# A change to a kernel

A Trainium2 kernel in raw Bass. Each change is traced through the code before it is run; then its result is given, and at the end why.

## The inputs

From the reference program:

~~~python
D_MODEL = 1024
BATCH = 1
SEQ = 512
DEPTH = 2
HEAD_DIM = 64
BLOCK = 128
A_Q_HEADS = 8
A_KV_HEADS = 2
A_WINDOW = 128
B_Q_HEADS = 8
B_KV_HEADS = 2
CMP_LEN = 32
CMP_STRIDE = 16
CMP_HIDDEN = 128
SLC_LEN = 64
N_SLC = 16
N_LOCAL_SLC = 2
B_WINDOW = 512
D_FF = 2816
CONV_WIDTH = 3
ROPE_THETA = 10000.0
EPS = 1e-6
TINY = 1e-30
A_WIDTH = A_Q_HEADS * HEAD_DIM
A_KV_WIDTH = A_KV_HEADS * HEAD_DIM
B_WIDTH = B_Q_HEADS * HEAD_DIM
B_KV_WIDTH = B_KV_HEADS * HEAD_DIM
N_NSA_GATES = 3 * B_Q_HEADS
IN_SIZES = (A_WIDTH, A_KV_WIDTH, A_KV_WIDTH,
            B_WIDTH, B_KV_WIDTH, B_KV_WIDTH, B_KV_WIDTH, B_KV_WIDTH, B_KV_WIDTH, B_KV_WIDTH,
            N_NSA_GATES, D_MODEL, D_MODEL)
IN_COLS = sum(IN_SIZES)
N_A_LAYERS = DEPTH // 2
N_B_LAYERS = DEPTH - N_A_LAYERS
DN_HEADS = 8
DN_HEAD_DIM = D_MODEL // DN_HEADS
DN_WIDTH = DN_HEADS * DN_HEAD_DIM
CONV_K = 4
DN_CHUNK = 64
DA_HEADS = 8
DA_HEAD_DIM = D_MODEL // (2 * DA_HEADS)
DA_V_DIM = 2 * DA_HEAD_DIM
Q_BLOCK = 128
def setup_inputs(seed=0):
    out = dict(first_inputs(seed))
    for name, value in second_inputs(seed + 1).items():
        if name != "x":
            out[name + "_2"] = value
    return out
def setup_inputs(seed=0):
    import zlib
    import numpy as np
    out = dict(_drawn_inputs(seed))
    spreads = {}
    factors = {'cmp_b1': 3.075,
     'ffn_conv_b': 3.242,
     'a_norm_w_2': 6.255,
     'b_lambda_2': 7.12,
     'b_subln_w_2': 6.424}
    for name, (base, spread) in spreads.items():
        noise = np.random.default_rng([zlib.crc32(name.encode()), seed]).standard_normal(out[name].shape)
        drawn = base * np.exp(spread * noise) if base else spread * noise
        out[name] = __import__('jax').numpy.asarray(drawn.astype(out[name].dtype))
    for name, factor in factors.items():
        out[name] = (out[name] * factor).astype(out[name].dtype)
    return out
~~~

## The kernel

This version passes the check below. Parts that the changes do not touch are left out, as marked.

~~~python
from contextlib import ExitStack, contextmanager
import math
import numpy as np
import concourse.bass as bass
from concourse import mybir
F32 = mybir.dt.float32
I32 = mybir.dt.int32
U32 = mybir.dt.uint32
F32R = mybir.dt.float32r
ALU = mybir.AluOpType
ACT = mybir.ActivationFunctionType
AX = mybir.AxisListType.X
P = 128
T = 512
NT = T // P
D = 1024
KD = D // P
LAYERS = 2
HD = 64
R = 8
HIGHS = 2
# ... lines 22 to 29 left out
SCALE = HD ** -0.5
# ... lines 31 to 34 left out
PAD = FIRST_SLOTS - LAYERS * sum(S_LAYER)
# ... lines 36 to 69 left out
class Sequence:
    def __init__(self, eng, settled, old, new, *channels):
        self.eng, self.settled, self.old, self.new = eng, settled, old, new
# ... lines 73 to 79 left out
    def step(self, mark=None, ch=None, inc=1):
        ch = ch or self.chief
        self.n[ch] = self.n.get(ch, 0) + inc
        if mark:
            self.new.marks[self.tag + mark] = {ch: (self.n[ch], [name for name, _ in self.loops])}
        return inc
# ... lines 86 to 88 left out
    def value(self, ch, n, loops, back=None):
# ... lines 90 to 105 left out
    def at(self, mark, of=None, back=None, first=False):
        counts = self.old.marks.get(self.tag + mark) or self.old.marks.get(mark)
        if counts is None:
            return 1
        ch = of or next(iter(counts))
        n, loops = counts[ch]
        return self.value(ch, n, [] if first else loops, back)
    def so_far(self, ch=None):
        ch = ch or self.chief
        return self.value(ch, self.n[ch], [name for name, _ in self.loops])
    def following(self, ch, plus=1):
# ... lines 117 to 135 left out
        for ch, n in self.n.items():
# ... lines 137 to 139 left out
    def count_of(self, tile, low, high):
        self.eng.sem_inc(self.settled, 1)
        return self.eng.value_load(tile, min_val=low, max_val=high)
def build(nc, ins, out, old, new):
    ctx = ExitStack()
    with ctx:
        def sb(name, shape, dt=F32):
            return ctx.enter_context(nc.sbuf_tensor(name, shape, dt))
        def semaphore(name):
            return ctx.enter_context(nc.semaphore(name))
        pe_done, act_done, dve_done, pool_done = (semaphore(n) for n in ("pe_done", "act_done", "dve_done", "pool_done"))
        slot_used = semaphore("slot_used")
        weights_cast, weights_split = semaphore("weights_cast"), semaphore("weights_split")
        settled = semaphore("settled")
        const_in, positions_in, gains_in, small_in, result_out = (
            semaphore(n) for n in ("const_in", "positions_in", "gains_in", "small_in", "result_out"))
        x_in = [semaphore(f"x_in{k}") for k in range(KD)]
        rows_gathered, rows_scattered, rows_written = (
            [semaphore(f"{n}{i}") for i in range(2)] for n in ("rows_gathered", "rows_scattered", "rows_written"))
        rows_back = [semaphore(f"rows_back{t}") for t in range(NT)]
        slot_in = [semaphore(f"slot_in{r}") for r in range(R)]
        expert_in = [[semaphore(f"expert_in{m}_{p}") for p in range(SLOTS_JOB)] for m in range(2)]
        (expert_used, expert_cast, expert_split, rows_turned, rows_high, rows_low, gate_silu, hidden_made,
         hidden_turned, hidden_high, hidden_low, output_out, gather_number, scatter_number) = (
            [semaphore(f"{n}{m}") for m in range(2)]
# ... lines 165 to 167 left out
        psum = ctx.enter_context(nc.psum_tensor("psum", [P, 8, 512], F32))
        const = sb("const", [P, CC_COLS])
        def cc(name):
            return const[:, CC[name][0]:CC[name][1]]
        ident, ones, perm = cc("ident"), cc("ones"), cc("perm")
# ... lines 173 to 188 left out
        ring_r = nc.alloc_sbuf_tensor_at("ring_rounded", [P, R * D], F32R, offset=nc.sbuf_base - 4 * R * D) \
            .rearrange("p (a c) -> p a c", a=R)
        x = sb("x", [P, KD, T])
        ARENA = 37464
        arena = sb("arena", [P, ARENA])
        arena_start = nc.sbuf_base - 4 * ARENA
        def rounded(name, part):
            tiles, cols = part.shape[1:]
            twin = nc.alloc_sbuf_tensor_at(name, [P, tiles * cols], F32R, offset=arena_start + 4 * part.offset)
            return twin.rearrange("p (a c) -> p a c", a=tiles)
        used = [0]
        def take(*dims):
# ... lines 201 to 204 left out
            part = arena[:, start:start + n]
            if len(dims) > 1:
                letters = "abcd"[:len(dims)]
                part = part.rearrange(f"p ({' '.join(letters)}) -> p {' '.join(letters)}",
# ... lines 209 to 216 left out
        sq = sigb
# ... lines 218 to 226 left out
        cosT, sinT, rs = take(T), take(T), take(T)
# ... lines 228 to 246 left out
        highs = rounded("highs", arena[:, ARENA - HIGHS * D:].rearrange("p (a c) -> p a c", a=HIGHS))
# ... lines 248 to 257 left out
        def two_highs(name, part):
            both_ = rounded(name, part.rearrange("p (a b) t -> p a (b t)", b=2))
            return [both_[:, i, :] for i in range(2)]
# ... lines 261 to 284 left out
        xh = rounded("x_part0", take(KD, T))
        xl = [rounded(f"x_low{k}", (take(T) if k < 4 else z_slot(k)).unsqueeze(1))[:, 0] for k in range(KD)]
        late = arena[:, late_start:late_start + 8 * T].rearrange("p (a t) -> p a t", t=T)
        kd_b, vb_b, X_b = ([take(T), late[:, 2 * n], late[:, 2 * n + 1]] for n in range(3))
        K_b, T1_b, tg_b = ([take(T) for _ in range(n)] for n in (3, 2, 2))
        lt_b, M_b = ([take(T), late[:, 6 + n]] for n in range(2))
        K0_b, dm_b, osq_b = (take(T) for _ in range(3))
# ... lines 292 to 295 left out
        zo_high = [rounded(f"zo_high{g}", q_of(g).unsqueeze(1))[:, 0] for g in range(DH)]
        zo_low = [rounded(f"zo_low{g}", z_of(g).unsqueeze(1))[:, 0] for g in range(DH)]
# ... lines 298 to 306 left out
        assert used[0] <= ARENA - HIGHS * D
        used[0] = 0
        sq3 = take(KD, T)
        kda = take(KD, T)
        vda = take(NT, D)
        qda = take(KD, T)
        oda = take(KD, T)
        osq = take(KD, T)
        xlow3 = take(KD, T)
        pda = take(6, T)
        ptd = take(2, T)
        rs3 = take(T)
# ... lines 319 to 326 stand in the diff
        sq4 = ehigh[:, 0:4].rearrange("p a (b t) -> p (a b) t", t=T)
        htm = ehigh[:, 4:8]
        yt = ehigh[:, 8:12]
        y2 = ew[:, 0:8].rearrange("p (a b) c -> p a b c", b=2)
        rs4 = ew[:, 8, 0:T]
        lg = take(NT, 36)
        rt_all = take(6 * NT, 32)
        rt = [rt_all[:, NT * i:NT * i + NT] for i in range(6)]
        rc = take(24, NT)
# ... lines 336 to 351 left out
        ew_r, ehigh_r = ([rounded(f"{name}_r{p}", part[:, p:p + 1])[:, 0] for p in range(SLOTS_JOB)]
                         for name, part in (("ew", ew), ("ehigh", ehigh)))
        xT_high_r, xT_low_r, hT_high_r, hT_low_r = (rounded(n, v) for n, v in (
# ... lines 355 to 360 left out
        CHAIN = [(j, kind, qt, [k for k in (qt - 1, qt) if k >= 0] if kind == "A" else list(range(qt + 1)))
                 for j in range(4) for qt in range(NT) for kind in ("A", "cmp", "slc", "win")]
        NP = len(CHAIN)
        KEYS = {"A": 0, "slc": 1, "win": 2}
        def bank_of_tile(r):
            return r if r < 5 else (r - 5) % 4
        def bank_before(r):
            return r - 5 if r < 9 else r - 4
        LAST_PAIR_LAST = (0, 1, 2, 4, 5, 6, 3, 7)
# ... lines 370 to 382 stand in the diff
            _, kind, _, kts = CHAIN[p]
            return NC if kind == "cmp" else P * len(kts)
        @blk.sync
        def _(sp):
            seq = Sequence(sp, settled, old, new, "dma_const", "dma_pos", "dma_gains", "dma_x", "dma_out", "dma_small")
            apart = SM["gains"][1]
            sp.dma_start(small[:, 0:apart], ins["small"][0][:, 0:apart]).then_inc(gains_in, 16)
            for k in range(KD):
                sp.dma_start(x[:, k, :], ins["xT"][:, k, :]).then_inc(x_in[k], 16)
# ... lines 392 to 399 left out
            for r in range(4, R):
# ... lines 401 to 403 left out
            def used(turn, r):
                sp.wait_ge(slot_used, turn * R + (r + 1))
            def fill(i0, i1):
                with sp.Fori(i0, i1) as i:
                    for r in range(R):
                        used(i, r)
                        sp.dma_start(ring[:, r, :], wstream[bass.ds(i * R + r, 1)]
                                     .rearrange("o p n -> (o p) n")).then_inc(slot_in[r], 16)
            def fill_experts(m):
# ... lines 413 to 423 left out
                first = expert(0)
# ... lines 425 to 456 left out
        def _(pool):
            seq = Sequence(pool, settled, old, new, "pool", "dma_g0", "dma_g1", "dma_y0", "dma_y1")
            pool.sem_inc(pool_done, seq.step(inc=16))
# ... lines 460 to 512 left out
            def at(table):
                return bass.IndirectOffsetOnAxis(ap=table, axis=0)
            for m in ("m0", "m1"):
                pool.wait_ge(dve_done, seq.at(f"{m}.start"))
                pool.sem_inc(settled, 1)
# ... lines 518 to 524 left out
                pool.wait_ge(slot_used, seq.at(f"{m}.ex.begin.pe", of="slot"))
# ... lines 526 to 530 left out
                def number(dst, table, job, numbered):
                    pool.sem_inc(settled, 1)
                    pool.tensor_copy(dst.bitcast(I32), table[:, bass.ds(job, 1)].bitcast(I32)).then_inc(numbered, 1)
                    pool.wait_ge(numbered, job + 1)
                    pool.sem_inc(settled, 1)
# ... lines 536 to 541 left out
                def scatter(job):
                    number(sidx, idx, job, scatter_number[mi])
                    pool.wait_ge(output_out[mi], job + 2)
                    pool.sem_inc(settled, 1)
# ... lines 546 to 565 left out
        def _(pe):
            seq = Sequence(pe, settled, old, new, "pe", "slot", "split_pe")
            pe.sem_inc(pe_done, seq.step(inc=64))
            pe.sem_inc(slot_used, seq.step(ch="slot", inc=R))
# ... lines 570 to 575 left out
            def slot():
# ... lines 577 to 579 left out
            def weights():
                c = seq.n["slot"]
                pe.wait_ge(weights_split, seq.following("split_pe"))
                seq.step(ch="split_pe")
                return highs[:, c % HIGHS, :], ring_r[:, c % R, :]
            def product(acc, lhs, rhs, start, stop):
                pe.matmul(acc, lhs[0], rhs[0], start=start, stop=False)
                pe.matmul(acc, lhs[0], rhs[1], start=False, stop=False)
                return pe.matmul(acc, lhs[1], rhs[0], start=False, stop=stop)
            def tile(stage, r, src, drained=act_done, first=None):
                if r >= 4:
                    pe.wait_ge(drained, seq.at(f"{stage}.d{r - 4}"))
                w = [v.rearrange("p (k c) -> p k c", c=P) for v in weights()]
                for k in range(KD):
                    if r == 0 and first:
                        pe.wait_ge(dve_done, seq.at(f"{first}.lo{k}"))
                    mm = product(psum[:, r % 4, :], [v[:, k, :] for v in w],
                                 [v[:, k, :] for v in src], k == 0, k == KD - 1)
                mm.then_inc(slot_used, seq.step(f"{stage}.t{r}", ch="slot"))
# ... lines 599 to 638 left out
            def idle_products(n, bank):
                for _ in range(n):
                    pe.matmul(psum[:, bank, :], ones, const[:, 0:512], start=True, stop=True)
# ... lines 642 to 676 left out
            for l in range(LAYERS):
              with seq.layer(l):
# ... lines 679 to 744 left out
                def turn(p):
                    _, kind, qt, kts = CHAIN[p]
# ... lines 747 to 757 left out
                def weigh(p):
                    j, kind, qt, kts = CHAIN[p]
                    cols_out = slice(0, P) if kind == "A" else slice(P, 2 * P)
                    first, last = kind in ("A", "cmp"), kind in ("A", "win")
# ... lines 762 to 997 left out
            for r in range(8):
# ... lines 999 to 1005 left out
                for k in range(KD):
                    if r == 0:
                        pe.wait_ge(dve_done, seq.at(f"zo.lo{k}"))
                    mm = product(psum[:, WO_BANK[r % 4], :], [v[:, k, :] for v in w], [zo_high[k], zo_low[k]],
                                 k == 0, k == KD - 1)
                mm.then_inc(slot_used, seq.step(f"wo.t{r}", ch="slot"))
            layer_norm_sums("l0", sq2, total2, (7, 1))
            def experts(m, xsrc):
# ... lines 1014 to 1016 left out
                for k in range(KD):
# ... lines 1018 to 1022 left out
                    if k == 3:
                        pe.matmul(psum[:, 5, NT:NT + 36], ones, bias_rows[:, int(m[1]), :], start=True, stop=True)
                        pe.wait_ge(act_done, seq.at(f"{stage}.rs"))
# ... lines 1026 to 1147 left out
            pe.sem_inc(settled, 1)
# ... lines 1149 to 1152 left out
            def scores2(u):
                hd_, qt = u // 4, u % 4
                if qt == 0:
                    pe.wait_ge(act_done, seq.at(f"qk.d{2 * hd_ + 1}"))
                if u >= 2:
                    pe.wait_ge(act_done, seq.at(f"a{u - 2}.e"))
                for s_ in range(2):
                    dims = slice(HD * s_, HD * s_ + HD)
                    pe.matmul(psum[:, 2 * (u % 2) + s_, 0:(qt + 1) * P], qda[dims, hd_, qt * P:(qt + 1) * P],
                              kda[dims, hd_, 0:(qt + 1) * P], start=True, stop=True) \
                        .then_inc(pe_done, seq.step(f"a{u}.S"))
            for r in range(2 * FIRST_HEADS):
# ... lines 1165 to 1172 left out
                w = [v.rearrange("p (k c) -> p k c", c=P) for v in weights()]
                for k in range(KD):
                    mm = product(psum[:, bank_of[r], :], [v[:, k, :] for v in w], [v[:, k, :] for v in x_parts],
                                 k == 0, k == KD - 1)
                mm.then_inc(slot_used, seq.step(f"qk.t{r}", ch="slot"))
            fill_weights = []
            def fill_step(i):
                n, k = i // KD, i % KD
                if k == 0:
                    pe.wait_ge(act_done, seq.at(f"qk.d{2 * FIRST_HEADS + n - 2}"))
                    fill_weights[:] = [v.rearrange("p (k c) -> p k c", c=P) for v in weights()]
                mm = product(psum[:, (5, 7)[n % 2], :], [v[:, k, :] for v in fill_weights],
                             [v[:, k, :] for v in x_parts], k == 0, k == KD - 1)
                if k == KD - 1:
                    mm.then_inc(slot_used, seq.step(f"qk.t{2 * FIRST_HEADS + n}", ch="slot"))
            def turn2(u):
                pe.wait_ge(dve_done, seq.at(f"a{u}.p"))
                if u:
                    pe.wait_ge(act_done, seq.at(f"a{u - 1}.t"))
                for i in range(u % 4 + 1):
                    mm = pe.transpose(psum[:, 4, i * P:(i + 1) * P], pda[:, 2 * (u % 3), i * P:(i + 1) * P], ident)
                mm.then_inc(pe_done, seq.step(f"a{u}.T"))
            def weigh2(u):
# ... lines 1196 to 1211 stand in the diff
                    scores2(u + 2)
                steps = list(range(done, done + FILL[u]))
                done += FILL[u]
# ... lines 1215 to 1232 stand in the diff
        def _(act):
            seq = Sequence(act, settled, old, new, "act", "dma_h0", "dma_h1", "dma_b0", "dma_b1", "dma_b2", "dma_b3", "cast", "stream_act")
            seq.step(ch="stream_act", inc=R)
            act.sem_inc(act_done, seq.step(inc=64))
            for mi in range(2):
                act.sem_inc(output_out[mi], 1)
            def meet(stage):
                seq.note(f"{stage}.begin.act")
                act.wait_ge(act_done, seq.so_far())
                act.wait_ge(pe_done, seq.at(f"{stage}.begin.pe"))
                act.wait_ge(slot_used, seq.at(f"{stage}.begin.pe", of="slot"))
                act.wait_ge(dve_done, seq.at(f"{stage}.begin.dve"))
            def cast_weights(passed_over=0):
                r, value = seq.arrival("stream_act")
                act.wait_ge(slot_in[r], value)
                act.wait_ge(slot_used, seq.following("stream_act", -1 - passed_over))
                act.activation(highs[:, r % HIGHS, :], ring[:, r, :], ACT.Copy) \
                    .then_inc(weights_cast, seq.step(ch="cast"))
                seq.step(ch="stream_act")
            def high(stage, k, dst, src):
                act.wait_ge(dve_done, seq.at(f"{stage}.h{k}"))
                act.activation(dst[:, k, :], src[:, k, :], ACT.Copy) \
                    .then_inc(act_done, seq.step(f"{stage}.hi{k}"))
            def highs_of(stage, dst, src):
                for k in range(KD):
                    act.activation(dst[:, k, :], src[:, k, :], ACT.Copy) \
                        .then_inc(act_done, seq.step(f"{stage}.hi{k}"))
            def logs_and_exponentials():
                act.preload_act_table_set("natural_log_exp_and_others")
            def first_weights(high):
                for dst in high:
                    r, value = seq.arrival("stream_act")
                    act.wait_ge(slot_in[r], value)
                    act.activation(dst, ring[:, r, :], ACT.Copy) \
                        .then_inc(weights_cast, seq.step(ch="cast"))
                    seq.step(ch="stream_act")
            def highs_and_squares(stage, arrived, gain):
                for k in range(KD):
                    arrived(k)
                    act.activation(oab8_r[:, k, :], x[:, k, :], ACT.Copy, scale=gain[:, k:k + 1]) \
                        .then_inc(act_done, seq.step(f"{stage}.hi{k}"))
                    act.activation(sq[:, k, :], x[:, k, :], ACT.Square).then_inc(act_done, seq.step(f"{stage}.sq{k}"))
            def rstd(stage, div=D, eps="eps", bank=7):
                act.wait_ge(pe_done, seq.at(f"{stage}.ss"))
                act.activation(rs, psum[:, bank, :], ACT.Ln, bias=cc(eps), scale=1.0 / div) \
                    .then_inc(act_done, seq.step(f"{stage}.ln"))
                act.wait_ge(act_done, seq.so_far())
                act.activation(rs, rs, ACT.Exp, scale=-0.5).then_inc(act_done, seq.step(f"{stage}.rs"))
# ... lines 1281 to 1283 left out
            for l in range(LAYERS):
              with seq.layer(l):
# ... lines 1286 to 1301 left out
                for r in range(2, NFM):
# ... lines 1303 to 1308 left out
                    if r == 3:
                        act.wait_ge(pe_done, seq.at("n1.cols"))
                        act.activation(token_rs, psum[:, 7, 0:NT], ACT.Copy).then_inc(act_done, seq.step())
# ... lines 1312 to 1319 left out
                for kv in range(2):
                    act.wait_ge(slot_used, seq.at(f"cmp.u{kv}"))
                    act.activation(hid[:, kv, :], psum[:, 1 + kv, 0:2 * NC], ACT.Gelu_apprx_tanh,
                                        bias=sm("b1")[:, kv:kv + 1]).then_inc(act_done, seq.step(f"cmp.hid{kv}"))
# ... lines 1324 to 1332 left out
                def exps(p):
                    j, kind, _, _ = CHAIN[p]
# ... lines 1335 to 1337 left out
                    for g in range(2):
# ... lines 1339 to 1342 left out
                        act.activation(pbuf[:, u, 0:width(p)], psum[:, u, 0:width(p)], ACT.Exp, bias=c[:, 1, :],
                                       scale=SCALE, accum_out=c[:, 2, :]).then_inc(act_done, seq.step(f"h{p}.e"))
                def evict(p):
# ... lines 1346 to 1353 left out
                    act.activation(dst, src, ACT.Copy).then_inc(act_done, seq.step(f"h{p}.t"))
                def heads_out(q):
                    j, _, qt, _ = CHAIN[4 * q + 3]
# ... lines 1357 to 1362 left out
                act.wait_ge(slot_used, seq.at("tm.s3"))
                for t in (3, 0, 1, 2):
                    act.activation(values[:, :, t, :], psum[:, 4 + t, 0:3 * P].rearrange("p (b c) -> p b c", b=3), ACT.Copy,
                                   scale=token_rs[:, t:t + 1]).then_inc(act_done, seq.step())
                    act.activation(gate[:, t, :], psum[:, 4 + t, GATE_C:TM_COLS], ACT.Exp, scale=minus_token_rs[:, t:t + 1]) \
                        .then_inc(act_done, seq.step(f"tm.e{t}"))
                for p in range(0, NP, 2):
# ... lines 1370 to 1377 left out
                    if p % 4 == 2:
                        n = p // 4
                        act.wait_ge(slot_used, seq.at(f"gates.t{n}"))
# ... lines 1381 to 1385 left out
                for k in LAST_PAIR_LAST:
# ... lines 1387 to 1391 left out
                    act.activation(oab8_r[:, k, :], outs[:, k // 4, k % 4, :], ACT.Copy) \
                        .then_inc(act_done, seq.step(f"oab.hi{k}"))
# ... lines 1394 to 1405 left out
                for r in range(8):
                    act.wait_ge(slot_used, seq.at(f"out.t{r}"))
                    act.activation(oab8[:, r, :], psum[:, r % 4, :], ACT.Square) \
                        .then_inc(act_done, seq.step(f"n2.sq{r}"))
                    if r == 0:
                        logs_and_exponentials()
                    act.activation(y[:, r, :], psum[:, r % 4, :], ACT.Copy).then_inc(act_done, seq.step(f"out.d{r}"))
# ... lines 1413 to 1416 left out
                    if r == 6:
                        first_weights(up_high[2:4])
                        cast_weights(4)
                rstd("n2")
                cast_weights(4)
# ... lines 1422 to 1427 left out
                def high_g(k):
                    act.wait_ge(dve_done, seq.at(f"up.f{k}"))
                    act.activation(g_high(k), g_ff[:, k, :], ACT.Copy) \
                        .then_inc(act_done, seq.step(f"down.hi{k}"))
                for r in range(2, 2 * PAIRS):
                    if r == 3 or r >= 5:
                        cast_weights()
# ... lines 1435 to 1439 left out
                act.wait_ge(slot_used, seq.at(f"up.t{2 * PAIRS - 1}"))
                for k in range(PAIRS):
                    if k + HIGHS < PAIRS:
                        cast_weights()
                    for n in LATE_HIGHS[k]:
                        if n >= EARLY + 8:
                            act.wait_ge(slot_used, seq.at(f"down.t{n - EARLY - 8}"))
                        high_g(n)
                    if k == PAIRS - HIGHS - 2:
                        logs_and_exponentials()
                passed = PAD if l == LAYERS - 1 else 0
                seq.step(ch="stream_act", inc=passed)
                first_weights(next_high)
                if l + 1 < LAYERS:
                    cast_weights(4)
                for c in (7, 0, 1, 2, 3, 4, 5, 6):
                    if c == 6:
                        act.wait_ge(slot_used, seq.at(f"down.t{PAIRS - 1}"))
                    else:
# ... lines 1459 to 1468 stand in the diff
            def layer_norm(stage, which, sq_, rs_, banks=(7, 6)):
                for k in range(KD):
                    act.wait_ge(dve_done, seq.at(f"{stage}.c{k}"))
                    act.activation(sq_[:, k, :], x[:, k, :], ACT.Square) \
                        .then_inc(act_done, seq.step(f"{stage}.sq{k}"))
                act.wait_ge(pe_done, seq.at(f"{stage}.ss"))
                act.activation(rs_, psum[:, banks[1], :], ACT.Ln, bias=cc("lneps"), scale=1.0 / D) \
                    .then_inc(act_done, seq.step())
                act.wait_ge(act_done, seq.so_far())
                act.activation(rs_, rs_, ACT.Exp, scale=-0.5).then_inc(act_done, seq.step(f"{stage}.rs"))
                for k in range(KD):
                    if k == 4 and stage in ROUTED:
                        act.wait_ge(pe_done, seq.at(f"{ROUTED[stage]}.rc"))
                        act.activation(s2("ab")[:, 0:NT + 36], psum[:, 5, 0:NT + 36], ACT.Copy)                             .then_inc(act_done, seq.step(f"{stage}.rc"))
                    act.wait_ge(dve_done, seq.at(f"{stage}.n{k}"))
                    act.activation(x[:, k, :], x[:, k, :], ACT.Identity, bias=norm_rows[:, 2 * which + 1, k:k + 1],
                                   scale=norm_rows[:, 2 * which, k:k + 1]).then_inc(act_done, seq.step(f"{stage}.x{k}"))
# ... lines 1486 to 1489 left out
            for k in range(KD):
                act.wait_ge(dve_done, seq.at(f"L{LAYERS - 1}.n4.x{k}"))
                act.activation(xh[:, k, :], x[:, k, :], ACT.Copy).then_inc(act_done, seq.step(f"xdn.hi{k}"))
            def decay_terms():
# ... lines 1494 to 1499 left out
                act.activation(sc[:, 3, 0:8], s2("alog"), ACT.Exp).then_inc(act_done, seq.step())
                act.wait_ge(dve_done, seq.at("ab.abs"))
                act.activation(sc[:, 2, :], sc[:, 1, :], ACT.Exp, scale=-1.0).then_inc(act_done, seq.step())
                act.wait_ge(act_done, seq.so_far())
                act.activation(sc[:, 2, :], sc[:, 2, :], ACT.Ln, bias=cc("one")).then_inc(act_done, seq.step("ab.sp"))
            act.wait_ge(dve_done, seq.at("dn.zeros"))
            def dn_out(n):
                act.wait_ge(slot_used, seq.at(f"dn.t{n}"))
                if n >= 24:
                    act.activation(z_of(n - 24), psum[:, DN_BANK[n], :], ACT.Copy).then_inc(act_done, seq.step(f"dn.d{n}"))
# ... lines 1510 to 1524 left out
            def norm_square(m):
# ... lines 1526 to 1528 left out
                act.activation(norm_sq[m % 4], (q_of, k_of)[m % 2](m // 2), ACT.Square) \
                    .then_inc(act_done, seq.step(f"nq{m}.sq"))
            def norm_scale(which):
                logs_and_exponentials()
                for m in which:
                    act.wait_ge(pe_done, seq.at(f"nq{m}.ss"))
                    act.activation(norm_sq[m % 4], psum[:, norm_bank(m), :], ACT.Ln, bias=cc("eps")) \
                        .then_inc(act_done, seq.step(f"nq{m}.ln"))
                act.wait_ge(act_done, seq.so_far())
                for m in which:
                    act.activation(norm_sq[m % 4], norm_sq[m % 4], ACT.Exp, scale=-0.5) \
                        .then_inc(act_done, seq.step(f"nq{m}.rs"))
            for n in range(24):
# ... lines 1542 to 1548 left out
                if n >= 6 and n % 6 < 2:
                    first = 4 * (n // 6 - 1) + 2 * (n % 6)
                    norm_square(first)
                    norm_square(first + 1)
                if n == 6:
                    act.wait_ge(pe_done, seq.at("ab.gc"))
                    act.activation(bg[:, GC, :], psum[:, 5, 0:32], ACT.Copy).then_inc(act_done, seq.step("ab.gcc"))
                    act.activation(bg[:, EL, :], psum[:, 5, 32:64], ACT.Exp).then_inc(act_done, seq.step("ab.el"))
                    act.activation(sc[:, 4, :], psum[:, 5, 0:32], ACT.Exp).then_inc(act_done, seq.step("ab.egc"))
                    act.wait_ge(dve_done, seq.at("ab.dif"))
                    act.activation(bg[:, EKD, :], sc[:, 5, :], ACT.Exp).then_inc(act_done, seq.step("ab.ekd"))
            def row_exp(g):
# ... lines 1561 to 1563 left out
                act.activation(eg_b, psum[:, 6, :], ACT.Exp).then_inc(act_done, seq.step(f"d{g}.egb"))
            def decay(g):
                act.wait_ge(dve_done, seq.at(f"d{g}.masked"))
                act.activation(dm_b, dm_b, ACT.Exp).then_inc(act_done, seq.step(f"d{g}.dec"))
            def level_out(g, lev):
# ... lines 1569 to 1571 left out
                act.activation(T1_b[lev % 2], psum[:, 0, :], ACT.Copy).then_inc(act_done, seq.step(f"d{g}.Ts{lev}"))
            def new_values(g, t):
# ... lines 1574 to 1576 left out
                act.activation(vn_b, psum[:, 3, 0:P], ACT.Copy).then_inc(act_done, seq.step(f"d{g}.vn{t}"))
            def out_square(g):
                act.wait_ge(pe_done, seq.at(f"d{g}.o{NT - 1}"))
                act.activation(osq_b, psum[:, 4 + g % 2, :], ACT.Square).then_inc(act_done, seq.step(f"d{g}.osq"))
            def out_log(g):
# ... lines 1582 to 1584 left out
                act.activation(osq_b, psum[:, 1, :], ACT.Ln, bias=cc("eps"), scale=1.0 / P) \
                    .then_inc(act_done, seq.step(f"d{g}.ln"))
            def out_scale(g):
                act.wait_ge(act_done, seq.at(f"d{g}.ln"))
                act.activation(osq_b, osq_b, ACT.Exp, scale=-0.5).then_inc(act_done, seq.step(f"d{g}.ors"))
            def zo_hi(g):
                act.wait_ge(dve_done, seq.at(f"d{g}.z"))
                act.activation(zo_high[g], z_of(g), ACT.Copy).then_inc(act_done, seq.step(f"zo.hi{g}"))
# ... lines 1593 to 1645 left out
            def experts(m, which):
# ... lines 1647 to 1661 left out
                act.activation(rc[:, 9, :], rc[:, 8, :], ACT.Exp).then_inc(act_done, seq.step(f"{m}.e2"))
# ... lines 1663 to 1667 left out
                def cast(p, landed):
                    act.wait_ge(expert_in[mi][p], landed)
                    act.activation(ehigh_r[p], ew[:, p, :], ACT.Copy).then_inc(expert_cast[mi], 1)
                def rows_out(job):
                    act.wait_ge(rows_turned[mi], job + 1)
                    act.activation(xT_high_r.rearrange("p k c -> p (k c)"), psum[:, 0:2, :].rearrange("p b c -> p (b c)"),
                                   ACT.Copy).then_inc(rows_high[mi], 1)
# ... lines 1675 to 1713 left out
                for t in range(NT):
                    act.wait_ge(dve_done, seq.at(f"{m}.yt{t}"))
                    act.activation(sq4[:, 0:2, :].rearrange("p a t -> p (a t)"), yt[:, t, :], ACT.Copy,
# ... lines 1717 to 1720 left out
                layer_norm(m, which, sq4, rs4, (7, 1))
            experts("m0", 1)
            act.sem_inc(settled, 1)
            for half in range(2):
                for _ in range(4):
                    cast_weights()
                act.wait_ge(slot_used, seq.at(f"vda{half}.s3"))
                for t in range(NT):
                    act.activation(vda[:, t, 512 * half:512 * half + 512], psum[:, 4 * half + t, :], ACT.Copy) \
# ... lines 1730 to 1732 left out
            def qk_out(r):
                bank = bank_of[r] if r < 2 * FIRST_HEADS else (5, 7)[r % 2]
                dst, hd_ = QK_TILES[r]
                act.wait_ge(slot_used, seq.at(f"qk.t{r}"))
                act.activation(dst[:, hd_, :], psum[:, bank, :], ACT.Copy).then_inc(act_done, seq.step(f"qk.d{r}"))
                cast_weights()
# ... lines 1739 to 1741 left out
            act.wait_ge(dve_done, seq.at("lam.s"))
            act.activation(lam[:, 132:134], lam[:, 130:132], ACT.Exp).then_inc(act_done, seq.step("lam.e"))
            def exps2(u):
# ... lines 1745 to 1747 left out
                    act.wait_ge(pe_done, seq.at(f"a{u - 3}.T"))
                c = dcols[:, u % 4, :]
                for s_ in range(2):
                    act.activation(pda[:, 2 * (u % 3) + s_, 0:w], psum[:, 2 * (u % 2) + s_, 0:w], ACT.Exp,
                                   bias=c[:, 2 + s_:3 + s_], scale=SCALE, accum_out=c[:, 4 + s_:5 + s_]) \
                        .then_inc(act_done, seq.step(f"a{u}.e"))
            def head_out(hd_):
                act.wait_ge(pe_done, seq.at(f"a{4 * hd_ + 3}.o"))
# ... lines 1756 to 1766 stand in the diff
            for u in range(NU):
                if 1 < u + 1 < NU:
                    exps2(u + 1)
                w = (u % 4 + 1) * P
                act.wait_ge(pe_done, seq.at(f"a{u}.T"))
                if u >= 2:
                    act.wait_ge(pe_done, seq.at(f"a{u - 2}.o"))
# ... lines 1774 to 1793 stand in the diff
        def _(dve):
            seq = Sequence(dve, settled, old, new, "dve", "split", "stream_dve")
            seq.step(ch="stream_dve", inc=R)
            dve.sem_inc(dve_done, seq.step(inc=64))
            def split_weights(n, of=None):
                for i in range(n):
                    c = seq.n["stream_dve"]
                    high = highs[:, c % HIGHS, :] if of is None else of[i]
                    dve.wait_ge(weights_cast, seq.following("split"))
                    dve.tensor_tensor(ring_r[:, c % R, :], ring[:, c % R, :], high.bitcast(F32), ALU.subtract).then_inc(weights_split, seq.step(ch="split"))
                    seq.step(ch="stream_dve")
            def meet(stage):
# ... lines 1806 to 1808 left out
                dve.wait_ge(slot_used, seq.at(f"{stage}.begin.pe", of="slot"))
                dve.wait_ge(act_done, seq.at(f"{stage}.begin.act"))
            def low(stage, k, dst, src, hi):
                dve.wait_ge(act_done, seq.at(f"{stage}.hi{k}"))
                dve.tensor_tensor(dst[:, k, :], src[:, k, :], hi[:, k, :].bitcast(F32), ALU.subtract) \
                    .then_inc(dve_done, seq.step(f"{stage}.lo{k}"))
            def low_of(stage, k, gain):
                dve.wait_ge(act_done, seq.at(f"{stage}.hi{k}"))
                dve.scalar_tensor_tensor(h_r[:, k, :], x[:, k, :], gain[:, k:k + 1], oab8_r[:, k, :].bitcast(F32),
                                         ALU.mult, ALU.subtract).then_inc(dve_done, seq.step(f"{stage}.lo{k}"))
            def residual_and_lows(stage, dst, src, gain, low_k):
                dve.wait_ge(act_done, seq.at(f"{stage}.rs"))
                for k in range(KD + 2):
                    if k < KD:
                        dve.scalar_tensor_tensor(dst[:, k, :], src(k), gain[:, k:k + 1], rs, ALU.mult, ALU.mult) \
# ... lines 1824 to 1830 left out
            def sum_of_squares(stage, src, order=range(KD), which=None):
                for n, k in enumerate(order):
                    if which is not None and n not in which:
                        continue
                    dve.wait_ge(act_done, seq.at(f"{stage}.sq{k}"))
# ... lines 1836 to 1841 left out
            def add_up(acc, src, k, first=0):
                if k == first + 1:
                    dve.tensor_tensor(acc, src(first), src(k), ALU.add).then_inc(dve_done, seq.step())
# ... lines 1845 to 1847 left out
            def make_angles():
# ... lines 1849 to 1853 left out
                dve.tensor_scalar(ang, pf, cc("invf"), None, ALU.mult).then_inc(dve_done, seq.step())
# ... lines 1855 to 1859 left out
                dve.tensor_scalar(turns, turns, MAGIC, None, ALU.subtract).then_inc(dve_done, seq.step())
# ... lines 1861 to 1883 left out
            for l in range(LAYERS):
              with seq.layer(l):
# ... lines 1886 to 1914 left out
                dve.wait_ge(act_done, seq.at("n1.rs"))
                for r in range(NFM):
                    dve.wait_ge(slot_used, seq.at(f"fm.t{r}"))
# ... lines 1918 to 1935 left out
                def maxima(p):
                    j, kind, qt, _ = CHAIN[p]
# ... lines 1938 to 1962 left out
                def normalise(p):
                    j, kind, qt, _ = CHAIN[p]
# ... lines 1965 to 2048 left out
                for r in range(2 * PAIRS):
                    pair, half = r // 2, r % 2
# ... lines 2051 to 2077 left out
                passed = PAD if l == LAYERS - 1 else 0
# ... lines 2079 to 2129 left out
            def step(*args, mark=None, op=None):
                op(*args).then_inc(dve_done, seq.step(mark))
                dve.wait_ge(dve_done, seq.so_far())
# ... lines 2133 to 2316 left out
            def add_mix(stage, r, ps):
                dve.scalar_tensor_tensor(x[:, r, :], x[:, r, :], ALPHA, ps, ALU.mult, ALU.add) \
                    .then_inc(dve_done, seq.step(f"{stage}.r{r}"))
# ... lines 2320 to 2340 left out
            def experts(m):
# ... lines 2342 to 2445 left out
                def split(p, value):
                    dve.wait_ge(expert_cast[mi], value)
                    TT(ew_r[p], ew[:, p, :], ehigh_r[p].bitcast(F32), ALU.subtract).then_inc(expert_split[mi], 1)
                def rows_rest(job):
                    dve.wait_ge(rows_high[mi], job + 1)
                    TT(xT_low_r.rearrange("p k c -> p (k c)"), psum[:, 0:2, :].rearrange("p b c -> p (b c)"),
                       xT_high_r.rearrange("p k c -> p (k c)").bitcast(F32), ALU.subtract).then_inc(rows_low[mi], 1)
# ... lines 2453 to 2455 left out
                def hidden_rest(job):
                    dve.wait_ge(hidden_high[mi], job + 1)
                    TT(hT_low_r.rearrange("p f c -> p (f c)"), psum[:, 6, :],
                       hT_high_r.rearrange("p f c -> p (f c)").bitcast(F32), ALU.subtract).then_inc(hidden_low[mi], 1)
# ... lines 2460 to 2494 left out
                if m == "m0":
                    split_weights(2)
# ... lines 2497 to 2499 left out
            lp = s2("lam").rearrange("p (a b d) -> p a b d", a=2, b=2)
            step(lam[:, 0:128].rearrange("p (a d) -> p a d", a=2), lp[:, :, 0, :], lp[:, :, 1, :], ALU.mult,
                 op=dve.tensor_tensor)
            dve.tensor_reduce(lam[:, 130:132], lam[:, 0:128].rearrange("p (a d) -> p a d", a=2), AX, ALU.add) \
                .then_inc(dve_done, seq.step("lam.s"))
            split_weights(7 + 2 * FIRST_HEADS)
            dve.wait_ge(act_done, seq.at("lam.e"))
            step(lam[:, 134:135], lam[:, 133:134], lam[:, 132:133], ALU.subtract, op=dve.tensor_tensor)
            step(lam[:, 134:135], lam[:, 134:135], -LAM_INIT, None, ALU.add, op=dve.tensor_scalar)
            step(lam[:, 135:136], s2("subln"), 1.0 - LAM_INIT, None, ALU.mult, op=dve.tensor_scalar)
            def maxima2(u):
# ... lines 2511 to 2514 left out
                dve.tensor_tensor(banks[:, :, w - P:w], banks[:, :, w - P:w], rows(cc("causal"), 2), ALU.add) \
# ... lines 2516 to 2521 left out
            def combine(u):
                w = (u % 4 + 1) * P
                dve.wait_ge(act_done, seq.at(f"a{u}.e"))
                c = dcols[:, u % 4, :]
                p0, p1 = pda[:, 2 * (u % 3), 0:w], pda[:, 2 * (u % 3) + 1, 0:w]
                dve.reciprocal(c[:, 6:8], c[:, 4:6]).then_inc(dve_done, seq.step())
                dve.wait_ge(dve_done, seq.so_far())
                dve.tensor_tensor(c[:, 8:9], c[:, 7:8], lam[:, 134:135], ALU.mult) \
                    .then_inc(dve_done, seq.step())
                dve.tensor_scalar(p0, p0, c[:, 6:7], None, ALU.mult).then_inc(dve_done, seq.step())
# ... lines 2532 to 2537 stand in the diff
            for u in range(NU):
                if 1 < u + 1 < NU:
# ... lines 2540 to 2556 stand in the diff
                if r < KD - 1:
                    add_up(total3, lambda k: x[:, k, :], r)
                    seq.note("l1.acc")
            layer_norm("l1", rs3)
            experts("m1")
def constants():
    c = np.zeros((P, CC_COLS), np.float32)
    def put(name, a):
        c[:, CC[name][0]:CC[name][1]] = a
    i = np.arange(P)
    put("ident", np.eye(P))
    put("ones", np.ones((P, P)))
# ... lines 2569 to 2591 left out
    put("eps", EPS)
# ... lines 2593 to 2613 left out
def lay_out(a):
# ... lines 2615 to 2624 left out
        slots.append(by_token(np.concatenate([va, vsb, vwb, gn], axis=1)))
# ... lines 2626 to 2628 left out
        slots.append(np.concatenate([ba, bb], axis=2))
# ... lines 2630 to 2667 left out
    ln = np.stack([a[n][l] for l in range(LAYERS) for n in ("ln_mix_g_2", "ln_mix_b_2", "ln_ffn_g_2", "ln_ffn_b_2")])
# ... lines 2669 to 2691 left out
    for _ in range(3):
# ... lines 2693 to 2702 left out
~~~

## The check

Each version is built for the chip and then run in the instruction-level simulator with its race detector on. The run must end, and the outputs must be finite and agree with the reference within bounds. A version can fail by a data race, a semaphore race, a deadlock, NaN or inf, wrong values, a read of memory that it has not written, or a refusal by the build. The simulator fills memory that was never written with NaN and refuses most reads of bytes that still belong to an earlier tile.

## Change 1, to the kernel above

~~~diff
--- before.py
+++ after.py
@@ -319,8 +319,11 @@
         total3 = pda[:, 0]
         lam = take(160)
         dcols = take(4, 16)
-        sq3_r, oda_r, kda_r, xlow3_r = (rounded(n, v) for n, v in (
-            ("sq3_r", sq3), ("oda_r", oda), ("kda_r", kda), ("xlow3_r", xlow3)))
+        sq3_r, xlow3_r = (rounded(n, v) for n, v in (
+            ("sq3_r", sq3), ("xlow3_r", xlow3)))
+        kda_r, oda_r = ([rounded(f"{name}_r{k}", part[:, k:k + 1])[:, 0] for k in range(KD)]
+                        for name, part in (("kda", kda), ("oda", oda)))
+        wo2_high = two_highs("wo2_high", sq3[:, 0:4])
         used[0] = 0
         ew = take(SLOTS_JOB, D)
         ehigh = take(SLOTS_JOB, D)
@@ -370,13 +373,14 @@
         NU = 8 * NT
         FIRST_HEADS = 3
         QK_TILES = [(dst, hd) for hd in range(8) for dst in (kda, qda)]
-        FILL = [4 if u < 8 else 3 for u in range(24)] + [0] * 8
+        FILL = [4 if u % 5 == 0 and u < 25 else 3 if u < 25 else 0 for u in range(32)]
         FILL_DONE = {}
         for _u in range(NU):
             for _i in range(sum(FILL[:_u]), sum(FILL[:_u + 1])):
                 if _i % KD == KD - 1:
                     FILL_DONE.setdefault(_u, []).append(_i // KD)
-        SUMS = [(0, 0), (1, 1), (2, 5), (3, 7), (4, 2), (5, 3), (6, 4), (7, 6)]
+        WO2_BANK = [5, 7, 0, 1, 2, 3, 5, 4]
+        WO2_EARLY = {u: [(0, u - 25), (1, u - 25)] for u in range(25, 31)}
         TURNS = [(QA + j, fm[:, QA + j]) for j in range(4)] + [(KA, keys_r[:, 0])] \
             + [(QB + j, turned_q[:, j]) for j in range(4)] + [(KS, keys_r[:, 1]), (KW, keys_r[:, 2])]
         def width(p):
@@ -1196,16 +1200,29 @@
                 hd_, qt = u // 4, u % 4
                 pe.wait_ge(act_done, seq.at(f"a{u}.t"))
                 if qt == 0 and hd_:
-                    pe.wait_ge(act_done, seq.at(f"dan.in{hd_ - 1}"))
+                    pe.wait_ge(act_done, seq.at(f"dan.ln{hd_ - 1}"))
                 for i in range(qt + 1):
                     mm = pe.matmul(psum[:, 6, qt * P:(qt + 1) * P], vda[:, i, hd_ * P:(hd_ + 1) * P],
                                    ptd[:, u % 2, i * P:(i + 1) * P], start=(i == 0), stop=(i == qt))
                 mm.then_inc(pe_done, seq.step(f"a{u}.o"))
-            def sums_of(which):
-                for hd_, bank in which:
-                    pe.wait_ge(act_done, seq.at(f"dan.sq{hd_}"))
-                    pe.matmul(psum[:, bank, :], ones, osq[:, hd_, :], start=True, stop=True) \
-                        .then_inc(pe_done, seq.step(f"dan.ss{hd_}"))
+            def head_sum(hd_):
+                pe.wait_ge(act_done, seq.at(f"dan.in{hd_}"))
+                pe.matmul(psum[:, 6, :], ones, osq[:, hd_, :], start=True, stop=True) \
+                    .then_inc(pe_done, seq.step(f"dan.ss{hd_}"))
+            wo2_weights = []
+            def wo2_begin(high):
+                c = seq.n["slot"] + len(wo2_weights)
+                for i in range(2):
+                    seq.step(ch="split_pe")
+                pe.wait_ge(weights_split, seq.so_far("split_pe"))
+                for i in range(2):
+                    pair = (highs[:, (c + i) % HIGHS, :] if high is None else high[i], ring_r[:, (c + i) % R, :])
+                    wo2_weights.append([v.rearrange("p (k c) -> p k c", c=P) for v in pair])
+            def wo2_step(r, k):
+                pe.wait_ge(dve_done, seq.at(f"oo.lo{k}"))
+                pe.sem_inc(settled, 1)
+                return product(psum[:, WO2_BANK[r], :], [v[:, k, :] for v in wo2_weights[r]],
+                               [kda_r[k], oda_r[k]], k == 0, k == KD - 1)
             done = 0
             for u in range(NU):
                 if u + 2 < NU:
@@ -1215,18 +1232,32 @@
                 for i in steps[:-1]:
                     fill_step(i)
                 turn2(u)
+                if u % 4 == 1 and u > 4:
+                    head_sum(u // 4 - 1)
                 for i in steps[-1:]:
                     fill_step(i)
                 if u:
                     weigh2(u - 1)
-            sums_of(SUMS[:4])
             weigh2(NU - 1)
-            sums_of(SUMS[4:])
-            pe.wait_ge(act_done, seq.at("dan.rs0"))
-            idle_products(6, 4)
+            head_sum(7)
+            wo2_begin(None)
+            wo2_begin(wo2_high)
+            for k in range(8):
+                for r in range(4):
+                    mm = wo2_step(r, k)
+                    if k == KD - 1:
+                        mm.then_inc(slot_used, seq.step(f"wo2.t{r}", ch="slot"))
             pe.sem_inc(settled, 1)
-            for r in range(8):
-                tile("wo2", r, (kda_r, oda_r), drained=dve_done, first="oo")
+            for r in range(4, 8):
+                if r == 4:
+                    pe.wait_ge(act_done, seq.at(f"a{NU - 1}.e"))
+                if r == 6:
+                    pe.wait_ge(dve_done, seq.at("wo2.d0"))
+                w = [v.rearrange("p (k c) -> p k c", c=P) for v in weights()]
+                for k in range(KD):
+                    mm = product(psum[:, WO2_BANK[r], :], [v[:, k, :] for v in w],
+                                 [kda_r[k], oda_r[k]], k == 0, k == KD - 1)
+                mm.then_inc(slot_used, seq.step(f"wo2.t{r}", ch="slot"))
             layer_norm_sums("l1", sq3, total3)
             experts("m1", x)
         @blk.scalar
@@ -1459,10 +1490,10 @@
                         act.wait_ge(pe_done, seq.at(f"down.c{c}"))
                     act.activation(sq[:, c, :], psum[:, c, :], ACT.Square) \
                         .then_inc(act_done, seq.step(f"n4.sq{c}"))
+                if l + 1 == LAYERS:
+                    cast_weights(4 + passed)
                 rstd("n4")
                 cast_weights(4 + passed)
-                if l + 1 == LAYERS:
-                    cast_weights(4 + passed)
             def da_high(k):
                 act.wait_ge(act_done, seq.at(f"m0.x{k}"))
                 act.activation(sq3_r[:, k, :], x[:, k, :], ACT.Copy).then_inc(act_done, seq.step(f"xda.hi{k}"))
@@ -1756,11 +1787,17 @@
                 act.activation(oda[:, hd_, :], psum[:, 6, :], ACT.Copy).then_inc(act_done, seq.step())
                 act.activation(osq[:, hd_, :], psum[:, 6, :], ACT.Square).then_inc(act_done, seq.step(f"dan.sq{hd_}"))
                 seq.note(f"dan.in{hd_}")
-            def logs_of(which):
-                for hd_, bank in which:
-                    act.wait_ge(pe_done, seq.at(f"dan.ss{hd_}"))
-                    act.activation(osq[:, hd_, :], psum[:, bank, :], ACT.Ln, bias=cc("eps"), scale=1.0 / P) \
-                        .then_inc(act_done, seq.step())
+            def head_log(hd_):
+                act.wait_ge(pe_done, seq.at(f"dan.ss{hd_}"))
+                act.activation(osq[:, hd_, :], psum[:, 6, :], ACT.Ln, bias=cc("eps"), scale=1.0 / P) \
+                    .then_inc(act_done, seq.step(f"dan.ln{hd_}"))
+            def head_exp(hd_):
+                act.wait_ge(act_done, seq.at(f"dan.ln{hd_}"))
+                act.activation(osq[:, hd_, :], osq[:, hd_, :], ACT.Exp, scale=-0.5) \
+                    .then_inc(act_done, seq.step(f"dan.rs{hd_}"))
+            def head_high(hd_):
+                act.wait_ge(dve_done, seq.at(f"dan.o{hd_}"))
+                act.activation(kda_r[hd_], oda[:, hd_, :], ACT.Copy).then_inc(act_done, seq.step(f"oo.hi{hd_}"))
             exps2(0)
             exps2(1)
             qk_out(2 * FIRST_HEADS - 1)
@@ -1774,20 +1811,25 @@
                 act.activation(ptd[:, u % 2, 0:w], psum[:, 4, 0:w], ACT.Copy).then_inc(act_done, seq.step(f"a{u}.t"))
                 if u and u % 4 == 0:
                     head_out(u // 4 - 1)
+                if u > 4 and u % 4 == 1:
+                    head_log(u // 4 - 1)
+                if u > 4 and u % 4 == 2:
+                    head_exp(u // 4 - 1)
+                if u > 8 and u % 4 == 0:
+                    head_high(u // 4 - 2)
                 for n in FILL_DONE.get(u, ()):
                     qk_out(2 * FIRST_HEADS + n)
-            logs_of(SUMS[:4])
+                if u == 25:
+                    first_weights(wo2_high)
             head_out(7)
-            logs_of(SUMS[4:])
-            act.wait_ge(act_done, seq.so_far())
-            for hd_ in range(8):
-                act.activation(osq[:, hd_, :], osq[:, hd_, :], ACT.Exp, scale=-0.5) \
-                    .then_inc(act_done, seq.step(f"dan.rs{hd_}"))
-            for k in range(KD):
-                act.wait_ge(dve_done, seq.at(f"dan.o{k}"))
-                act.activation(kda_r[:, k, :], oda[:, k, :], ACT.Copy).then_inc(act_done, seq.step(f"oo.hi{k}"))
-            for _ in range(8 - HIGHS):
-                cast_weights()
+            head_high(6)
+            head_log(7)
+            head_exp(7)
+            head_high(7)
+            cast_weights(2)
+            cast_weights(2)
+            cast_weights()
+            cast_weights()
             layer_norm("l1", 2, sq3, rs3)
             experts("m1", 3)
         @blk.vector
@@ -2532,6 +2574,14 @@
                 dve.wait_ge(dve_done, seq.so_far())
                 dve.scalar_tensor_tensor(p0, p1, c[:, 8:9], p0, ALU.mult, ALU.add) \
                     .then_inc(dve_done, seq.step(f"a{u}.p"))
+            def head_low(k):
+                dve.wait_ge(act_done, seq.at(f"oo.hi{k}"))
+                dve.tensor_tensor(oda_r[k], oda[:, k, :], kda_r[k].bitcast(F32), ALU.subtract) \
+                    .then_inc(dve_done, seq.step(f"oo.lo{k}"))
+            def head_scale(hd_):
+                dve.wait_ge(act_done, seq.at(f"dan.rs{hd_}"))
+                dve.scalar_tensor_tensor(oda[:, hd_, :], oda[:, hd_, :], lam[:, 135:136], osq[:, hd_, :],
+                                         ALU.mult, ALU.mult).then_inc(dve_done, seq.step(f"dan.o{hd_}"))
             maxima2(0)
             maxima2(1)
             split_weights(1)
@@ -2540,17 +2590,20 @@
                     maxima2(u + 1)
                 combine(u)
                 split_weights(len(FILL_DONE.get(u - 1, ())))
-            for hd_ in range(8):
-                dve.wait_ge(act_done, seq.at(f"dan.rs{hd_}"))
-                dve.scalar_tensor_tensor(oda[:, hd_, :], oda[:, hd_, :], lam[:, 135:136], osq[:, hd_, :],
-                                              ALU.mult, ALU.mult).then_inc(dve_done, seq.step(f"dan.o{hd_}"))
-            for k in range(KD):
-                low("oo", k, oda_r, oda, kda_r)
+                if u == 26:
+                    split_weights(2, of=wo2_high)
+                if u > 4 and u % 4 == 3:
+                    head_scale(u // 4 - 1)
+                if u > 8 and u % 4 == 1:
+                    head_low(u // 4 - 2)
+            head_low(6)
+            head_scale(7)
+            head_low(7)
             for r in range(8):
                 dve.wait_ge(slot_used, seq.at(f"wo2.t{r}"))
-                add_mix("l1", r, psum[:, r % 4, :])
+                add_mix("l1", r, psum[:, WO2_BANK[r], :])
                 seq.note(f"wo2.d{r}")
-                if r < 8 - HIGHS:
+                if r < 4:
                     split_weights(1)
                 if 0 < r < KD - 1:
                     dve.wait_ge(dve_done, seq.at(f"l1.r{r}"))
~~~

### Trace

1. The diff, in order.
 - Views: `kda_r`, `oda_r` become per-head lists over the same bytes; `wo2_high` is two float32r views over `sq3[:, 0:4]`.
 - `FILL` changes to 4 where u%5==0 and 3 elsewhere, for u<25. `SUMS` goes; `WO2_BANK` and `WO2_EARLY` arrive.
 - PE: `weigh2` waits on `dan.ln`; `head_sum` writes bank 6; `wo2_begin` and `wo2_step` run four tiles k-outer; tiles 4 to 7 follow.
 - ACT at n4: one `cast_weights` moves before `rstd`.
 - ACT: `head_log`, `head_exp`, `head_high` are spread through the loop; `first_weights(wo2_high)` at u==25; four casts at the end.
 - DVE: `head_scale`, `head_low`, `split_weights(2, of=wo2_high)` at u==26; `add_mix` by `WO2_BANK`; splits for r<4.

2. Fill counts. QK tiles number 16, `FIRST_HEADS` 3, so 10 fill tiles, 80 steps. Old: 8*4+16*3=80. New: 25*3+5=80. Step u=24 ends at 80. Tile n finishes at u: sums through u are 4,7,10,13,16,20,23,26,29,32,36,39,42,45,48,52,55,58,61,64,68,71,74,77,80. Tiles end at u=2 (index 7, third step 7..9), 4 (15), 7 (23: sum 26 at u=7), 9 (31), 12 (39: sum 42 at u=12, since 39 is reached after u=11), 14 (47), 17 (55: u=16 covers 52..54), 19 (63), 22 (71), 24 (79). `FILL_DONE` is built from the same sums.

3. Deadline of the fill against its heads. Head 3 needs kda and qda tiles 6 and 7, first read by `scores2(12)`, issued on PE at u=10. Fill n=0,1 end at u=2,4, drained on ACT then. Head 4 (n=2,3: u=7,9) is needed at u=14; head 5 (12,14) at u=18; head 6 (17,19) at u=22; head 7 (22,24) at u=26. `scores2` waits `qk.d{2*hd_+1}`, and ACT drains tile 9 after `a24.t` at u=24, before anything PE at u=26 gates. The last step of u=24 comes after `turn2(24)`, so no cycle.

4. Bank 6 in `head_sum`. Head h finishes weighing at u=4h+4, `weigh2(4h+3)`. ACT at u=4h+4 runs `head_out(h)`, waiting `a{4h+3}.o`. PE at u=4h+5 issues `turn2`, then `head_sum(h)` waits `dan.in{h}`, then `weigh2(4h+4)` with qt 0. `weigh2` waits `dan.ln{h}`, which ACT issues at u=4h+5 after `a{4h+5}.t`, whose PE transpose precedes `head_sum`. Could ACT's u=4h+5 need `weigh2(4h+4)` first? It waits `a{u-2}.o`=`a{4h+3}.o`, and `exps2(u+1)` waits `a{u-2}.T`. No cycle. The condition `u > 4 and u%4==1` gives u=5,9,...,29: heads 0 to 6; head 7 after the loop. `dan.in` is noted after the squares, so both reads of bank 6 are counted.

5. In-place osq: Ln writes osq after `dan.ss`, when PE has read it; Exp waits `dan.ln`; u=6..30 gives heads 0..6. DVE `head_scale` at u=7..31 gives heads 0..6. `head_high` at ACT u=12..28 gives heads 1..5 for `u//4-2`: u=12 gives 1. What of head 0? u>8 and u%4==0 starts at 12, u//4-2 = 1. So u=8 is excluded and head 0's high is never made. The DVE condition `u > 8 and u%4==1` starts at u=9: 9//4-2=0, giving 0,1,...,5 at u=9,13,...,29. So `head_low(0)` at u=9 waits on `oo.hi0`.

6. Is `oo.hi0` stepped elsewhere? Explicit calls after the loop are `head_high(6)` and `head_high(7)`. In the loop u takes 12,16,20,24,28. The calls cover 1,2,3,4,5,6,7. `head_high` is defined once, and no other printed added line writes `kda_r[0]`. Next the meaning of `seq.at("oo.hi0")` must be settled: `counts is None: return 1`. The marks come from `old`, the previous build pass, so a mark that never exists yields value 1, and `act_done` is bumped by 64 at the start. The wait therefore passes at once and there is no deadlock.

7. Then `head_low(0)` on DVE at u=9 reads `kda_r[0].bitcast(F32)`, the old key tile of head 0 (`kda[:,0]`, written by `qk_out(0)`), and `oda[:,0]` after `head_scale(0)` at u=7. It computes `oda_r[0] = oda[0] - kda[0]`. The bytes are written, so no NaN arises, and ordering of the read against the ACT write of kda[0] is long closed through scores and exps. Read against read by PE is harmless.

8. PE tile k=0 forms `w_high*(kda_r[0] + oda_r[0])` plus `w_low*kda_r[0]`. With the high part as unrounded head-0 keys, kda_r[0]+oda_r[0] sums to about oda[0] again. The product omits only w_low*oda_r[0]. So is the fault numerically small? The split still sums: high = keys K, low = oda−K rounded to float32r. w·x = w_h·K + w_h·(x−K) + w_l·K, whereas the exact value has w_l·x. The errors include w_l·(x−K) and the rounding of low, each at about a single float32r rounding of x−K. That is lower precision than the two-part product, not gross error.

9. A correction of step 5's count is worth a check: `u > 8` on ACT for `u % 4 == 0` excludes u=8, where `u//4-2`=0 is head 0. At u=8 `dan.o0` is due from DVE u=7, so the call would fit there; the printed condition leaves it out. However kda_r[0] as float32r: `kda` is written by `qk_out` through the plain F32 view `dst[:, hd_, :]`, while PE reads it as a rounded operand. The Trainium skill does not say whether unrounded bits under a float32r operand are refused; both views alias by address.

10. Weight stream. `first_weights(wo2_high)` at u=25 casts two slots into sq3[0:4]. The x high `sq3_r` is read last by fill at u=24; ACT at u=25 waits `a25.T`, which PE issues after fill 79, and in-order matmul completion (PSUM page of the Trainium skill) closes the overwrite. DVE splits at u=26. At u=25 DVE `split_weights(len(FILL_DONE[24]))` takes one more. Splits before the loop are 7+6 and 1, then 10: V tiles 8 plus 16 qk slots is 24; 13+1+10=24. So two wo2 slots remain cast in `highs` ahead, and they are split at u=10.. by lag: `qk_out` casts once each, 16 casts. DVE total before u=26 equals 24 plus whatever split_weights(2) at m0 gives, the extra 2 covering the `highs` pair.

11. So streams: slots 24,25 in `highs` (parity fits HIGHS), slots 26,27 in `wo2_high`. `wo2_begin(None)` then `wo2_begin(wo2_high)` match. DVE: 2 (m0) +13+1+10=26, then 2 of wo2_high, then 4 for r<4. ACT: 2+2+4. The late `cast_weights(2)` reuses `highs` waiting slot_used −3, that is slots 24,25 freed; `highs` index c%2 agrees.

12. Bank hazards: tiles 0..3 use 5,7,0,1. Bank 0,1 last held scores of u=30, read by exps2(30), before `a30.p` and `a31` work; `turn2(30)` on PE waits it. Banks 2,3 wait `a31.e`. Bank 5 reuse waits `wo2.d0`; bank 4 was drained by `a31.t`. Closed.

13. Overwrite of kda_r by high h at ACT u=4h+8: scores of head h finished at PE u=4h+1. Closed. PE's `oo.lo0` is stepped, and it does not cover ACT `oo.hi0`, which does not exist.

14. Weighing: the dropped `head_high(0)` is certain on every schedule. The waits fall back to 1, so nothing hangs; the bytes are initialised, so nothing is NaN. The keys are of ordinary size, so errors are about one rounding of x−K times the weights. The subln factor 6.424 makes the outputs larger. Whether the bound is crossed depends on its tightness; downstream routing to experts in `m1` can flip on small differences. The forecast is wrong values, with a pass as the alternative if the cancelling sum stays within the bound.

Verdict before the run: it gives wrong values (chance of passing: 30 in 100).

### Result

The version read memory that it had not written, or went out of bounds.

~~~text
RuntimeError: Attempt to read data for sbuf tensor kda_r0_87 (id: 50) accessed memory that's potentially conflicting with
  - arena (line 147, 
~~~

## Trying a fix

Steps 5 and 6 found this: `head_high` runs for heads 1 to 7 only. The reported `kda_r0` is `kda_r[0]`, read by `head_low(0)` at u=9. Its bytes were last written through `arena` by `qk_out`, so the rounded view holds nothing of its own. The quoted line 147 belongs to `arena`.

~~~diff
--- before.py
+++ after.py
@@ -1816,5 +1816,5 @@
                 if u > 4 and u % 4 == 2:
                     head_exp(u // 4 - 1)
-                if u > 8 and u % 4 == 0:
+                if u > 4 and u % 4 == 0:
                     head_high(u // 4 - 2)
                 for n in FILL_DONE.get(u, ()):
~~~

ACT now makes high 0 at u=8, and the loop covers heads 0 to 5. It waits for `dan.o0`, which DVE issues at u=7 from the `dan.rs0` of ACT's u=6, so no cycle forms. PE finished the scores of head 0 at u=1, so its keys are free. `oo.hi0` now exists for `head_low(0)`. The casts and splits balance; the remaining risk is a hidden fault in the late banks or in left-out waits. Chance of passing: 85 in 100.

The patched version passed the check.

The run confirms that `u > 4` supplies `head_high(0)` and that no further fault shows in the check; the patched version was not run on a chip. The patch cures the fault: head 0 now gets its rounded high part, and its low part waits for it. It gives up nothing of the change. Making both parts of head 0 after the loop would also order the write before the read (not run), but they would no longer be spread among the attention steps.

## Why change 1 failed

The stated check decides the case: most reads of bytes that still belong to an earlier tile are refused, this one among them, whether or not the bytes hold finite numbers. A view built by `rounded` is a tensor of its own over part of `arena`, so a write through `kda` does not count as a write of `kda_r[0]`.

Before the change, the loop `for k in range(KD)` on the scalar engine wrote a high part for every head. Each `low` waited for a mark that existed, so each head's part of `kda_r` was written under that name before it was read.

On a chip, head 0's high part would be its old keys and its low part the output minus those keys. The sum nearly restores the value at lower precision, so how far the output moves is not settled (not run).

The trace in hindsight. Steps 5 and 6 found the missing call and the wait that falls back to 1. Step 7 stopped short at "The bytes are written, so no NaN arises". That is true of the bytes, but it asked only whether the bytes held finite data, not under which name they were written. For head 0 no write to `kda_r[0]` precedes the read, so the refusal comes before any value is compared.

Step 9 noticed the two views and asked only about unrounded bits. Steps 8 and 14 ranked rounding error, which the run never reached. Step 14 left out the same question with "the bytes are initialised", so its forecast of wrong values missed the refusal.

The fill ends, bank uses and split totals in steps 2, 3, 10 and 12 agree with the printed code. One remark in step 10 does not: the two wo2 slots in `highs` are the last two of the 26 splits, so they are split at u = 23 and 25, after the fill tiles that end at u = 22 and 24, and not at "u=10..". That slip did no harm. The trace named no second fault, and the patched version showed none in the check.

To carry over. When a change spreads a per-head loop over conditions on u, list the heads that each engine's condition yields. Then check that every aliased view is written under its own name before it is read, even if its bytes already hold finite data.
